# A change to a kernel

A Trainium2 kernel in Tile. Each change is traced through the code before it is run; then its result is given, and at the end why.

## The inputs

From the reference program:

~~~python
D_MODEL = 1024
BATCH = 1
SEQ = 1024
DEPTH = 1
GRID_W = 64
CTX_LEN = 256
D_MIX = D_MODEL
ML_HEADS = 4
ML_HEAD_DIM = 128
ML_WIDTH = ML_HEADS * ML_HEAD_DIM
HG_HEADS = 4
HG_HEAD_DIM = 128
HG_WIDTH = HG_HEADS * HG_HEAD_DIM
ML_COLS = 4 * ML_WIDTH + 4 * ML_HEADS
HG_COLS = 5 * HG_WIDTH
IN_COLS = ML_COLS + HG_COLS
CONV_W = 3
D_FF = 2816
ML_CHUNK = 64
HG_CHUNK = 32
N_MOD = 6
EPS = 1e-6
kernel_name = "hybrid_mlstm_hgrn2_convffn_prefix_block"
F32 = jnp.float32
_drawn_inputs = setup_inputs
def setup_inputs(seed: int = 0) -> dict:
    key = jax.random.key(seed)
    ks = jax.random.split(key, 24)
    nrm = lambda k, shape, s: jax.random.normal(k, shape, F32) * s
    L, D = DEPTH, D_MODEL
    gate_b = jnp.concatenate([
        nrm(ks[8], (L, ML_HEADS), 0.1),
        jnp.linspace(3.0, 6.0, ML_HEADS, dtype=F32)[None] + nrm(ks[9], (L, ML_HEADS), 0.1),
        nrm(ks[10], (L, ML_HEADS), 0.1),
        jnp.linspace(3.0, 6.0, ML_HEADS, dtype=F32)[None] + nrm(ks[11], (L, ML_HEADS), 0.1)], axis=-1)
    return {
        "x": nrm(ks[0], (BATCH, SEQ, D), 1.0),
        "c": nrm(ks[1], (BATCH, D), 1.0),
        "ctx": nrm(ks[2], (BATCH, CTX_LEN, D), 1.0),
        "c_ctx": nrm(ks[3], (D,), 1.0),
        "w_mod": nrm(ks[4], (L, D, N_MOD * D), D ** -0.5),
        "b_mod": nrm(ks[5], (L, N_MOD * D), 0.02),
        "norm1_w": 1.0 + nrm(ks[6], (L, D), 0.05),
        "w_in": nrm(ks[7], (L, D, IN_COLS), D ** -0.5),
        "mlstm_gate_b": gate_b,
        "mlstm_conv_w": nrm(ks[12], (L, CONV_W, CONV_W, 2 * ML_WIDTH), 1.0 / CONV_W),
        "mlstm_norm_w": 1.0 + nrm(ks[13], (L, ML_WIDTH), 0.05),
        "hgrn_lb_logits": nrm(ks[14], (2, L + 1, HG_WIDTH), 0.1),
        "hgrn_norm_w": 1.0 + nrm(ks[15], (L, HG_WIDTH), 0.05),
        "w_out": nrm(ks[16], (L, D_MIX, D), D_MIX ** -0.5),
        "norm2_w": 1.0 + nrm(ks[17], (L, D), 0.05),
        "w_up": nrm(ks[18], (L, D, 2 * D_FF), D ** -0.5),
        "ffn_conv_w": nrm(ks[19], (L, CONV_W, CONV_W, 2 * D_FF), 1.0 / CONV_W),
        "w_down": nrm(ks[20], (L, D_FF, D), D_FF ** -0.5),
        "final_norm_w": 1.0 + nrm(ks[21], (D,), 0.05),
    }
def setup_inputs(seed=0):
    import zlib
    import numpy as np
    out = dict(_drawn_inputs(seed))
    spreads = {}
    factors = {'ctx': 3.131,
     'norm1_w': 2.676,
     'mlstm_norm_w': 13.486,
     'hgrn_lb_logits': 8.0,
     'hgrn_norm_w': 3.017,
     'norm2_w': 4.051}
    for name, (base, spread) in spreads.items():
        noise = np.random.default_rng([zlib.crc32(name.encode()), seed]).standard_normal(out[name].shape)
        drawn = base * np.exp(spread * noise) if base else spread * noise
        out[name] = __import__('jax').numpy.asarray(drawn.astype(out[name].dtype))
    for name, factor in factors.items():
        out[name] = (out[name] * factor).astype(out[name].dtype)
    return out
~~~

## The kernel

This version passes the check below. Parts that the changes do not touch are left out, as marked.

~~~python
import itertools
import math
from contextlib import ExitStack
import concourse.bass as bass
import concourse.tile as tile
from concourse import bass_utils, mybir
from concourse._compat import with_exitstack
F32 = mybir.dt.float32
F32R = mybir.dt.float32r
I32 = mybir.dt.int32
AF = mybir.ActivationFunctionType
ALU = mybir.AluOpType
PSUM = bass.MemoryType.PSUM
DRAM = bass.MemoryType.DRAM
P = 128
D = 1024
KD = D // P
T = 1024
TC = 256
TA = T + TC
NCX = TC // P
NLT = T // P
# ... lines 23 to 28 left out
EPS = 1e-6
# ... lines 30 to 70 left out
def kernel_body(ctx: ExitStack, tc: tile.TileContext, A: dict, out: bass.AP):
    nc = tc.nc
    ms_cm = tc.manual_schedule(engines={mybir.EngineType.PE})
    ms_cm.__enter__()
    V, S, G, PE, SY = nc.vector, nc.scalar, nc.gpsimd, nc.tensor, nc.sync
# ... lines 76 to 83 left out
    def take(units, n):
        for _ in range(n):
            next(units, None)
# ... lines 87 to 92 left out
    SY.dma_start(out=cst, in_=A["cst"])
# ... lines 94 to 104 left out
    neghalf = cst[:, P + 89:P + 96]
# ... lines 106 to 110 left out
    scd = dp.tile([1, D], F32, name="scd")
    x1d = [dp.tile([P, D], F32, name=f"x1d{i}") for i in range(NLT)]
    def split_weights(src, eng=None, big=None):
        st = wp.tile([P, 8 * P], F32, name="wst", bufs=3)
        SY.dma_start(out=st, in_=src)
        halves = []
        for i in range(2):
# ... lines 118 to 122 left out
            halves.append((wh, wl))
        return halves
    hp_cm = pool("h", side="left")
    hp = hp_cm.__enter__()
# ... lines 127 to 139 left out
    vp = vp_cm.__enter__()
# ... lines 141 to 149 left out
    act_cm = tc.manual_schedule(engines={mybir.EngineType.Activation, mybir.EngineType.SP, mybir.EngineType.DVE,
                                         mybir.EngineType.Pool})
    act_cm.__enter__()
# ... lines 153 to 155 left out
    SY.dma_start(out=crow, in_=A["crow"])
    sel = sp.tile([P, 2], F32, name="sel")
    SY.dma_start(out=sel, in_=A["lmask0"][:, 0:2])
# ... lines 159 to 161 left out
    scb = [vp.tile([P, D], F32, name="scl"), sp.tile([P, D], F32, name="scb")]
    xk = [hp.tile([P, TA], F32, name=f"x{k}", tag=f"hl{k + 1}")[:, TC:TA] for k in range(KD - 1)]
    xk.append(stage("x7", 0))
# ... lines 165 to 173 left out
    for k in range(KD):
        SY.dma_start(out=xk[k], in_=A["xcT"][k * P:(k + 1) * P, TC:TA])
    for k in range(KD):
        for g, gs in enumerate(x7g):
            if k == 0:
                S.activation(ssq[g], xk[k][:, gs], AF.Square)
            elif k == KD - 1 or g == 0:
                w_ = gs if k == KD - 1 else slice(0, T)
                n_ = w_.stop - w_.start
                sq = sp2.tile([P, T], F32, name="sq", tag="ld", bufs=8)
                S.activation(sq[:, 0:n_], xk[k][:, w_], AF.Square)
            if k:
                V.tensor_tensor(ssq[g], ssq[g], sq[:, 0:512] if k == KD - 1 else sq[:, gs], op=ALU.add)
# ... lines 187 to 191 left out
    V.tensor_scalar(b1, bmod[:, 8:16], 1.0, None, op0=ALU.add)
    def row_rstd(src, m):
# ... lines 194 to 198 left out
        V.tensor_scalar(ms[:, 0:m], ss[:, 0:m], 1.0 / D, EPS, op0=ALU.mult, op1=ALU.add)
        G.tensor_tensor(rr[:, 0:m], ms[:, 0:m], neghalf[:, 0:m], op=ALU.pow)
# ... lines 201 to 210 left out
    def sh_load(k):
        modw["h", k] = sp2.tile([P, KD, P], F32, name="wsh", tag="ld", bufs=8)
        SY.dma_start(out=modw["h", k], in_=A["wsh"][k].rearrange("p (a c) -> p a c", a=KD))
    def sc_load(k):
        modw["c", k] = sp2.tile([P, D], F32, name="wsc", bufs=8)
        SY.dma_start(out=modw["c", k], in_=A["wsc"][D + k * P:D + (k + 1) * P, :])
# ... lines 217 to 226 left out
    def mod_out(k):
        V.tensor_scalar(modc[k][0], modw["p", k][:, P:P + 2], bmod[:, k:k + 1], None, op0=ALU.add)
    def mod_scale(k, j):
        aj = modc[k][1][:, j:j + 1]
        w = modw["c", k]
        V.scalar_tensor_tensor(w if j else stage("junk", 2), w, 1.0, scb[j], op0=ALU.mult, op1=ALU.mult, accum_out=aj)
        V.tensor_scalar(aj, aj, b1[:, k:k + 1], n1w[:, k:k + 1], op0=ALU.add, op1=ALU.mult)
# ... lines 234 to 242 left out
    def h_hi(k, j):
# ... lines 244 to 248 left out
        S.activation(hi, x_, AF.Identity, bias=sh[:, j:j + 1], scale=a1[:, j:j + 1])
        S.activation(x_, x_, AF.Identity, bias=sh[:, j:j + 1], scale=a1[:, j:j + 1])
    def h_lo(k, j):
# ... lines 252 to 255 left out
        if j == 0:
            V.scalar_tensor_tensor(lo, x_, modc[k][0][:, 0:1], raw(hi), op0=ALU.add, op1=ALU.subtract)
        else:
            V.tensor_tensor(lo, x_, raw(hi), op=ALU.subtract)
    def ctx_load():
        xc = [stage(f"xc{i}", 4 - i).rearrange("p (k t) -> p k t", k=4) for i in range(2)]
        cx["x"] = [xc[k // 4][:, k % 4, :] for k in range(KD)]
        for i in range(2):
            SY.dma_start(out=xc[i], in_=A["xcT"][4 * i * P:4 * (i + 1) * P, 0:TC].rearrange("(k p) t -> p k t", p=P))
    def ctx_square():
        cx["s"] = sp.tile([P, TC], F32, name="ssqc")
        for k in range(KD):
            x_ = cx["x"][k]
            if k == 0:
                S.activation(cx["s"], x_, AF.Square)
            else:
                sq = sp2.tile([P, TC], F32, name="sqc")
                S.activation(sq, x_, AF.Square)
                V.tensor_tensor(cx["s"], cx["s"], sq, op=ALU.add)
            yield
    def w_load(src, u):
        st = wp.tile([P, 8 * P], F32, name="wst", bufs=3)
        SY.dma_start(out=st, in_=src[u])
        return st
    def w_split(st, eng):
        hs_ = []
        for i in range(2):
# ... lines 283 to 287 left out
            hs_.append((wh, wl))
# ... lines 289 to 299 left out
    def mod2_tile(i, st=False, sc=None):
        w = sp2.tile([P, D], F32, name="wsc", bufs=8) if st else wp.tile([P, D], F32, name="wst", bufs=3)
        SY.dma_start(out=w, in_=A["wmod2"][i * P:(i + 1) * P, :])
        with tc.high_priority(offset=-HPM):
            V.scalar_tensor_tensor(w, w, 1.0, scb[0] if sc is None else sc, op0=ALU.mult, op1=ALU.mult,
                                     accum_out=mod2[:, i:i + 1])
# ... lines 306 to 308 left out
    lord = [(f, k) for f, k in zip(LOADS[::2], map(int, LOADS[1::2]))]
    def load(*upto):
        while lord:
            f, k = lord.pop(0)
            if f == "w":
                wvs.append(w_load(wv, k))
# ... lines 315 to 339 left out
    SY.dma_start(out=wgr, in_=A["wgt"].rearrange("p (a c) -> p a c", a=KD))
# ... lines 341 to 347 left out
    po = dict(zip(LAT0, [pls[0][:, 0:512], pls[0][:, 512:1024], pls[1][:, 0:512], pls[1][:, 512:1024], pc_tile("pv2")]))
    csq = ctx_square()
    order = [*range(KD // 2, KD), *range(KD // 2)]
    for k in range(KD):
# ... lines 352 to 364 left out
        if k == KD - 2:
            take(csq, NC0)
    load("w", 3)
    SY.dma_start(out=scd, in_=scb[0][0:1, :])
# ... lines 369 to 372 left out
    take(csq, KD - NC0)
    split(G)
    pls = [pl_tile("pv0"), pl_tile("pv1")]
    po = dict(zip([*LAT1, *CTX], [pls[0][:, 0:512], pls[0][:, 512:1024], pc_tile("pv2"), pls[1][:, 0:512], pls[1][:, 512:1024]]))
# ... lines 377 to 381 left out
    for k in range(KD):
# ... lines 383 to 391 left out
        mod_scale(order[k], 1)
# ... lines 393 to 395 left out
        if k in CTXH:
            h_ctx(order[4 * CTXH.index(k):4 * CTXH.index(k) + 4])
# ... lines 398 to 413 left out
    for i, k in enumerate(order):
# ... lines 415 to 419 left out
        if i == 3:
            wvs.append(w_load(A["wvhg"], 0))
# ... lines 422 to 434 left out
    act_cm.__exit__(None, None, None)
    act_cm = tc.manual_schedule(engines={mybir.EngineType.Activation})
    act_cm.__enter__()
# ... lines 438 to 441 left out
    def inproj_mm(halves, pl, pc):
        outs = [(pl[0], TC, TC + 512), (pl[1], TC + 512, TA)]
        if pc is not None:
            outs.append((pc, 0, TC))
        for k in range(KD):
# ... lines 447 to 452 left out
            yield
    TT = list(range(NCX, NCH)) + list(range(NCX))
    def mod2_finish():
        V.tensor_tensor(mod2, mod2, bmod[:, 16:48], op=ALU.add)
        V.scalar_tensor_tensor(a2, a2, 1.0, n2w, op0=ALU.add, op1=ALU.mult)
# ... lines 458 to 464 left out
    def tok_round(src, rnd, eng=None, mods=None, alt=False, nxt=None):
        po = list(two(pl_tile("pv0")))
# ... lines 467 to 472 left out
        for u in range(4):
            halves = nxt
            for kk in range(2):
                k = 2 * u + kk
                wh, wl = halves[kk]
                for i in range(5):
# ... lines 479 to 483 left out
                    yield
# ... lines 485 to 496 left out
    def filler(units, flips, slots):
        acc = [0.0, 0]
        def fill(n):
            acc[0] += n
            acc[1] += 1
            if flips is not None and acc[1] in slots:
                next(flips, None)
            while acc[0] >= 1.0:
                next(units, None)
                acc[0] -= 1.0
        return fill
    def zz_units(h, halves=None):
        st = {}
        nxt = [halves or split_weights(A["wcm"][CMO["zf"] + h], V)]
        def units():
            pc = pc_tile(f"pc{h}")
            for j, kind in enumerate(("zf", "zb")):
# ... lines 514 to 517 left out
                for k, _u in enumerate(inproj_mm(hv_, two(pl), pcs)):
                    if k == 1 and j == 0:
                        nxt.append(split_weights(A["wcm"][CMO["zb"] + h], V))
                    yield
# ... lines 522 to 526 left out
    hv = hv_cm.__enter__()
    vhg = [hv.tile([P, 512], F32, name=f"vhg{t}") for t in range(NCH)]
    def head_norm(hs, g, work, eng):
        s8 = work.tile([P, NLT], F32, name="s8", tag="s8")
        r8 = work.tile([P, NLT], F32, name="r8", tag="r8")
        g4 = slice(4 * g, 4 * g + 4)
        for c in range(4 * g, 4 * g + 4):
            sq = work.tile([P, P], F32, name="junk", tag="junk")
            S.activation(sq, hs[:, c, :], AF.Square, accum_out=s8[:, c:c + 1])
        V.tensor_scalar(s8[:, g4], s8[:, g4], 1.0 / P, EPS, op0=ALU.mult, op1=ALU.add)
        G.tensor_tensor(r8[:, g4], s8[:, g4], neghalf[:, 0:4], op=ALU.pow)
        eng.tensor_tensor(hs[:, g4, :], hs[:, g4, :], r8[:, g4].unsqueeze(2).to_broadcast([P, 4, P]), op=ALU.mult)
    def head_flip(hs, g, nwcol, mo, gated):
# ... lines 540 to 545 left out
        else:
            S.activation(mo[:, gs], pt, AF.Copy, scale=nwcol)
# ... lines 548 to 550 left out
    def lower_bounds():
        SY.dma_start(out=lbl, in_=A["lbl"].rearrange("p (a b c) -> p a b c", a=2, b=2))
        V.tensor_tensor(lbm, lbl[:, :, 0, :], lbl[:, :, 1, :], op=ALU.max)
        V.tensor_tensor(lbl, lbl, lbm.unsqueeze(2).to_broadcast([P, 2, 2, H]), op=ALU.subtract)
        S.activation(lbl, lbl, AF.Exp)
        V.tensor_tensor(lbm, lbl[:, :, 0, :], lbl[:, :, 1, :], op=ALU.add)
        V.reciprocal(lbm, lbm)
        V.tensor_tensor(lb, lbl[:, :, 0, :], lbm, op=ALU.mult)
        V.tensor_scalar(lbm, lb, -1.0, 1.0, op0=ALU.mult, op1=ALU.add)
    with ExitStack() as es:
# ... lines 561 to 564 left out
        SY.dma_start(out=mmask, in_=A["mmask"].rearrange("p (a b) -> p a b", a=2))
        convw = ml.tile([P, 8, 9], F32, name="convw")
        SY.dma_start(out=convw, in_=A["mlcw"].rearrange("p (a b) -> p a b", a=8))
        pass
        tasks = []
        acc = [0.0, 0.0]
        def work(n):
            acc[1] += n
            while acc[1] >= 1.0 and tasks:
                try:
                    next(tasks[0])
                    acc[1] -= 1.0
                except StopIteration:
                    tasks.pop(0)
            if not tasks:
                acc[1] = 0.0
# ... lines 581 to 590 left out
        orders = [list(range(NCH)), [1, 0] + list(range(NCH - 1, 1, -1))]
        def gate_math(units):
# ... lines 593 to 595 left out
            SY.dma_start(out=trif, in_=A["tri"].rearrange("p (a b) -> p a b", a=2))
# ... lines 597 to 599 left out
            V.tensor_tensor(g03, g03, gk3[:, :, 0:16], op=ALU.add)
# ... lines 601 to 609 left out
            S.activation(Fa, Fa, AF.Exp, scale=-1.0)
# ... lines 611 to 614 left out
            take(units, GF[1])
# ... lines 616 to 623 left out
            take(units, GF[2])
# ... lines 625 to 636 left out
            take(units, GF[3])
# ... lines 638 to 641 left out
            for step in range(NCH):
                for d in range(2):
# ... lines 644 to 646 left out
                    V.tensor_tensor(MN[:, d, c, :], MN[:, d, c, :], BL[:, d, c, :], op=ALU.add)
# ... lines 648 to 651 left out
            take(units, GF[4])
# ... lines 653 to 657 left out
            SY.dma_start(out=gd, in_=cm)
            take(units, GF[5])
            gtp = sc_tile("gtp")
            PE.matmul(gtp[:, 0:P], cm, ident, start=True, stop=True)
            V.tensor_tensor(flat(EM), B, gtp[:, 0:P], op=ALU.add)
            S.activation(flat(EM), flat(EM), AF.Exp, scale=-1.0)
            V.tensor_scalar(flat(EM), flat(EM), 1.0 / QS, None, op0=ALU.mult)
            for d in range(2):
                cs = slice(0, NCH)
                V.tensor_tensor(BL[:, d, cs], BL[:, d, cs], MN[:, d, cs], op=ALU.subtract)
                V.tensor_tensor(WS[:, d, cs], U[:, d, cs], BL[:, d, cs], op=ALU.add)
                V.tensor_tensor(DEC[:, d, cs], M[:, d, cs], BL[:, d, cs], op=ALU.add)
# ... lines 670 to 672 left out
        def conv_img(acc, src, wcol, kset=None):
            a3 = acc.rearrange("p (r c) -> p r c", c=GW)
            s3 = src.rearrange("p (r c) -> p r c", c=GW)
            S.activation(acc, src, AF.Copy, scale=wcol(4))
            yield
            for dy in (0, -1, 1):
                for dx in (-1, 0, 1):
                    if dy == 0 and dx == 0:
                        continue
                    if (dy, dx) != (0, -1):
                        yield
                    r0, r1 = max(0, -dy), GH - max(0, dy)
                    c0, c1 = max(0, -dx), GW - max(0, dx)
                    V.scalar_tensor_tensor(
                        a3[:, r0:r1, c0:c1], s3[:, r0 + dy:r1 + dy, c0 + dx:c1 + dx],
                        wcol((dy + 1) * 3 + dx + 1), a3[:, r0:r1, c0:c1], op0=ALU.mult, op1=ALU.add)
        def conv_row(acc, src, n, wcol):
            S.activation(acc, src, AF.Copy, scale=wcol(4))
            V.scalar_tensor_tensor(acc[:, 1:n], src[:, 0:n - 1], wcol(3), acc[:, 1:n], op0=ALU.mult, op1=ALU.add)
            V.scalar_tensor_tensor(acc[:, 0:n - 1], src[:, 1:n], wcol(5), acc[:, 0:n - 1], op0=ALU.mult, op1=ALU.add)
        def ml_units(h):
# ... lines 694 to 701 left out
            def units():
                for j, (kind, with_ctx) in enumerate(specs):
# ... lines 704 to 706 left out
                    for k, _u in enumerate(inproj_mm(halves, two(pl), pc)):
                        if k == 1 and j < 2:
                            nxt.append(sp_(j + 1))
                        if k == KD - 1:
# ... lines 711 to 713 left out
                            else:
                                tasks.append(t_)
                        yield
            return units(), st
        def ml_k(h, pl, pc, st):
# ... lines 719 to 721 left out
            yield from conv_img(kt[:, TC:TA], pl, wk)
            conv_row(kt[:, 0:TC], pc, TC, wk)
            yield
# ... lines 725 to 730 left out
            yield
        def ml_q(h, pl, pc, st):
# ... lines 733 to 735 left out
            yield from conv_img(qt, pl, wq)
            sq = ml4.tile([P, T], F32, name="msq", tag="w4")
            S.activation(sq, qt, AF.Sigmoid)
            G.tensor_tensor(qt, qt, sq, op=ALU.mult)
            yield
        def ml_o(h, pl, pc, st):
# ... lines 742 to 744 left out
            yield
        def ml_prep(h, qt):
            Wt = []
            Qs = []
            for d in range(2):
                g4 = ml4.tile([P, NLT, P], F32, name="g4", tag="w4")
                SY.dma_start(out=g4, in_=gdv[h, d * 16 + NCX:d * 16 + NCH, :].partition_broadcast(P))
                w4 = ml4.tile([P, NLT, P], F32, name="w4t", tag="w4")
                V.tensor_tensor(w4, g4, mmask[:, d, :].unsqueeze(1).to_broadcast([P, NLT, P]), op=ALU.max)
                for c in range(NLT):
                    S.activation(w4[:, c, :], w4[:, c, :], AF.Exp, scale=-1.0, bias=U[:, d, NCX + c, h:h + 1])
                G.tensor_tensor(g4, g4, M[:, d, NCX:NCH, h:h + 1].to_broadcast([P, NLT, P]), op=ALU.subtract)
                S.activation(g4, g4, AF.Exp, scale=-1.0)
                V.tensor_tensor(g4, g4, qt.rearrange("p (c t) -> p c t", c=NLT), op=ALU.mult)
                Wt.append(w4)
                Qs.append(g4)
            return Wt, Qs
        def ml_scan(h, cur, fill, rate, pre):
# ... lines 763 to 775 left out
            def update_(d, Cst, c, first, eng=None):
# ... lines 777 to 783 left out
                else:
                    V.scalar_tensor_tensor(Cn, Cst, DEC[:, d, c, h:h + 1], st[:, 0:P + 1], op0=ALU.mult, op1=ALU.add)
                return Cn
            def lead(d):
                Cs = []
                for i in range(NCX + 1):
                    Cs.append(update(d, Cs[-1] if Cs else None, orders[d][i], i == 0, V if LE[d] == "V" else G))
# ... lines 791 to 793 left out
            with tc.high_priority(offset=HPP):
                Wt, Qs = pre or ml_prep(h, qt)
# ... lines 796 to 806 left out
            hs = ml4.tile([P, NLT, P], F32, name="hs", tag="w4")
            for d in range(2):
                order = orders[d]
                Cs = lead(1) if d else Cs0
                lat = order[NCX:]
                groups = [lat[0:3], lat[3:6], lat[6:8]]
                for grp in groups:
# ... lines 814 to 817 left out
                    for c in grp:
                        j = c - lo
                        i = order.index(c)
                        PE.matmul(ndv[:, j, :], Wt[d][:, c - NCX, :], vml[c][:, h, :], start=True, stop=False)
                        PE.matmul(ndv[:, j, :], Qs[d][:, c - NCX, :], Cs[i - 1], start=False, stop=True)
                        if i + 1 < NCH - 1:
                            Cs.append(update(d, Cs[-1], order[i + 1], False))
                        fill(rate)
                    hpc = tc.high_priority(offset=HPD)
                    hpc.__enter__()
# ... lines 828 to 836 left out
                    else:
                        for j in range(n):
                            V.scalar_tensor_tensor(hs[:, l0 + j, :], ndv[:, j, 0:P], dn[:, j, :], hs[:, l0 + j, :],
                                                   op0=ALU.mult, op1=ALU.add)
                    hpc.__exit__(None, None, None)
# ... lines 842 to 844 left out
        def ml_flip(h, hs, sg):
            for g in range(2):
                head_flip(hs, g, mlnw[:, h:h + 1], sg, True)
                yield
            SY.dma_start(out=mixd[h], in_=sg)
        units, cur = ml_units(0)
        def busy(units, n):
            for j, _u in enumerate(units):
# ... lines 853 to 855 left out
                yield
        units = itertools.chain(vhg_round(0, nxt), busy(units, 3))
        gate_math(units)
        act_cm.__exit__(None, None, None)
        run(units)
        rnd1 = busy(vhg_round(1), 0.5)
        take(rnd1, 36)
        work(1000)
        pre = ml_prep(0, cur["q"])
        run(rnd1)
        flips = None
        for h in range(H):
# ... lines 868 to 876 left out
            hs_ = ml_scan(h, cur, fill, RL if last else (R0 if h == 0 else R1), pre)
            pre = None
# ... lines 879 to 890 left out
    vp_cm.__exit__(None, None, None)
    sgp_cm = pool("sg", bufs=3, side="right")
    sgp = sgp_cm.__enter__()
    with ExitStack() as es:
# ... lines 895 to 901 left out
        SY.dma_start(out=lmask, in_=A["lmask"].rearrange("p (a b) -> p a b", a=5))
        lmask0 = hg.tile([P, 32], F32, name="lmask0")
        SY.dma_start(out=lmask0, in_=A["lmask0"])
        def q_evac(st, pls):
            QQ = hg2.tile([P, 2, T], F32, name="QQ")
# ... lines 907 to 911 left out
        def q_units(h, st, after):
            halves = split_weights(A["wcm"][CMO["hq"] + h], V)
            def units():
                pl = two(pl_tile(f"pl_hq{h}"))
                for k, _u in enumerate(inproj_mm(halves, pl, None)):
# ... lines 917 to 920 left out
                    yield
            return units()
        def hg_units(h):
            st = {}
            hold = []
            qu = q_units(h, st, lambda: hold.append(split_weights(A["wcm"][CMO["zf"] + h], V)))
            def units():
                yield from qu
                zu, zst = zz_units(h, hold[0])
                st.update(zst)
                for _u in zu:
                    st.update(zst)
                    yield
            return units(), st
        def hg_gates(h, st, KK, FF, d):
            for X, sgn in ((FF, 1.0), (KK, -1.0)):
                for (c0, c1, src) in ((0, TC, st[d][0]), (TC, TA, st[d][1])):
                    S.activation(X[:, d, c0:c1], src, AF.Sigmoid, scale=sgn)
                if sgn > 0:
                    G.tensor_scalar(X[:, d, :], X[:, d, :], lbm[:, d, h:h + 1], lb[:, d, h:h + 1], op0=ALU.mult, op1=ALU.add)
# ... lines 941 to 944 left out
        def qview(QQ, ci, o, n, Bl):
            return bass.AP(QQ.tensor, QQ.offset + ci * P + o,
                           [list(QQ.ap[0]), [2 * Bl, n // (2 * Bl)], [T + Bl, 2], [1, Bl]])
        lefts = []
        def hg_scan(h, KK, FF, QQ, fill, RT, done):
            Ad = hg.tile([P, NLT, HB], F32, name="Ad")
            Tps = [None, None]
            for l in range(-1, NLEV):
                Bl = 1 << max(l, 0)
                for g in range(2):
# ... lines 955 to 957 left out
                    if l < 5:
                        ks = slice(TC + g * 512, TC + (g + 1) * 512)
                        X = hg2.tile([P, 512], F32, name="X")
                        if l < 0:
                            V.tensor_tensor(X, KK[:, 0, ks], KK[:, 1, ks], op=ALU.add)
                        else:
                            src = bass.AP(KK.tensor, KK.offset + TC + g * 512,
                                          [list(KK.ap[0]), [2 * Bl, 512 // (2 * Bl)], [TA + Bl, 2], [1, Bl]])
# ... lines 966 to 1000 left out
                    kv = bass.AP(KK.tensor, KK.offset + c0, [list(KK.ap[0]), [TA + Bl, 2], [2 * Bl, nk], [1, Bl]])
                    tk = bass.AP(FF.tensor, FF.offset + c0 + Bl, [list(FF.ap[0]), [TA - Bl, 2], [2 * Bl, nk], [0, Bl]])
                    V.tensor_tensor(kv, kv, tk, op=ALU.mult)
                    nq = 512 // (2 * Bl)
                    for d in range(2):
                        qv = bass.AP(QQ.tensor, QQ.offset + (1 - d) * T + g * 512 + (1 - d) * Bl,
                                     [list(QQ.ap[0]), [2 * Bl, nq], [1, Bl]])
                        tq = bass.AP(FF.tensor, FF.offset + d * TA + TC + g * 512 + d * Bl,
                                     [list(FF.ap[0]), [2 * Bl, nq], [0, Bl]])
# ... lines 1010 to 1015 left out
            At = hg.tile([P, NLT, P], F32, name="At")
# ... lines 1017 to 1021 left out
            SS = hg.tile([P, 2, NLT, P], F32, name="SS")
            vs = slice(h * P, (h + 1) * P)
            prev = [None, None]
            orders = [list(range(NCH)), [1, 0] + list(range(NCH - 1, 1, -1))]
            for g in range(3):
                idx = list(range(4 * g, min(4 * g + 4, NCH - 1)))
                n = len(idx)
                KTs = []
                for d in range(2):
# ... lines 1031 to 1037 left out
                    KTs.append(KT)
# ... lines 1039 to 1042 left out
                for d in range(2):
# ... lines 1044 to 1048 left out
                    hpc.__enter__()
                    for jj, i in enumerate(idx):
# ... lines 1051 to 1055 left out
                        else:
                            V.scalar_tensor_tensor(dst, prev[d], tot[:, d, c:c + 1], sj, op0=ALU.mult, op1=ALU.add)
                        prev[d] = dst
                    hpc.__exit__(None, None, None)
            return At, SS
        def hg_out(h, QQ, At, SS, mid=iter(())):
            vs = slice(h * P, (h + 1) * P)
            hs = hg.tile([P, NLT, P], F32, name="hs")
# ... lines 1064 to 1076 left out
        def hg_flip(h, hs):
            mo = hg.tile([P, T], F32, name="mo", tag="At")
            for g in range(2):
                head_flip(hs, g, hgnw[:, h:h + 1], mo, False)
                yield
            SY.dma_start(out=mixd[4 + h], in_=mo)
        def gate_units(h, sg):
            halves = split_weights(A["wcm"][CMO["hg"] + h], V)
            pl = pl_tile(f"pl_hg{h}")
            for k, _u in enumerate(inproj_mm(halves, two(pl), None)):
# ... lines 1087 to 1089 left out
                yield
# ... lines 1091 to 1093 left out
        SY.dma_start(out=sc2, in_=scd.partition_broadcast(P))
        def with_mods(units, steps):
            for j, _u in enumerate(units):
# ... lines 1097 to 1099 left out
                yield
        hs = None
        for h in range(H):
# ... lines 1103 to 1108 left out
            QQ = stt["q"]
# ... lines 1110 to 1112 left out
            else:
# ... lines 1114 to 1116 left out
                for i in range(H):
                    sgs.append(sgp.tile([P, T], F32, name="sg") if i < 3 else hg2.tile([P, T], F32, name="sg3", tag="QQ"))
                    seq.append(gate_units(i, sgs[i]))
# ... lines 1120 to 1123 left out
            def done():
                for _ in units:
                    pass
                if h == H - 1:
                    hp_cm.__exit__(None, None, None)
                    opp_cm = pool("op", side="left")
                    lefts.append((opp_cm, opp_cm.__enter__()))
# ... lines 1131 to 1141 left out
        def mix_load(k):
            st = opp.tile([P, T], F32, name="mst", bufs=2)
            SY.dma_start(out=st, in_=mixd[k])
# ... lines 1145 to 1167 left out
        def out_first():
# ... lines 1169 to 1171 left out
            yield
            for k in range(KD):
# ... lines 1174 to 1189 left out
                if k == FLIP + 2:
                    g1bc = opp.tile([P, D], F32, name="g1bc")
                    bcast_cols(g1bc, mod2[:, 0:KD], pts)
                    pts.append(g1bc)
                out_k(accs, k, halves)
                yield
            pts.append(nxt)
# ... lines 1197 to 1202 left out
    sgp_cm.__exit__(None, None, None)
    hv_cm.__exit__(None, None, None)
    h2_cm = pool("h2", side="right")
    h2p = h2_cm.__enter__()
    h2h = [h2p.tile([P, T], F32R, name=f"h2h{k}") for k in range(KD)]
    h2l = [h2p.tile([P, T], F32R, name=f"h2l{k}") for k in range(KD)]
    with ExitStack() as es:
        o2 = es.enter_context(pool("o2", bufs=2, side="right"))
        def out_x1(accs):
            x1s = {}
            for t, po in accs.items():
                x1 = o2.tile([P, D], F32, name="x1", bufs=3)
# ... lines 1215 to 1222 left out
        def out_norm(x1s, eng):
            prev = None
            for t, x1 in list(x1s.items()) + [(None, None)]:
                if t is not None:
                    xt = o2.tile([P, D], F32, name="xt", bufs=5)
                    SY.dma_start(out=xt, in_=A["x"][t * P:(t + 1) * P, :])
                    eng.tensor_tensor(x1, x1, xt, op=ALU.add)
                    SY.dma_start(out=x1d[t], in_=x1)
                    s1 = o2.tile([P, 2], F32, name="s1", bufs=4)
                    S.activation(xt, x1, AF.Square, accum_out=s1[:, 0:1])
                    G.tensor_scalar(s1[:, 0:1], s1[:, 0:1], 1.0 / D, EPS, op0=ALU.mult, op1=ALU.add)
                    G.tensor_tensor(s1[:, 1:2], s1[:, 0:1], neghalf[:, 0:1], op=ALU.pow)
                if prev is not None:
                    xt_, x1_, s1_, t_ = prev
                    S.activation(xt_, x1_, AF.Copy, scale=s1_[:, 1:2])
# ... lines 1238 to 1240 left out
                yield
        def norm_t(xn, tps):
            grp = list(xn)
# ... lines 1244 to 1246 left out
            for k0 in range(0, KD, per):
# ... lines 1248 to 1252 left out
                for k in range(k0, k0 + per):
                    tv = tb[:, (k - k0) * n:(k - k0 + 1) * n]
                    S.activation(h2h[k][:, ts_], tv, AF.Identity, bias=sh2[:, k:k + 1], scale=a2[:, k:k + 1])
                    tmp = o2.tile([P, 384], F32, name="ntmp")
                    with tc.high_priority(offset=HPN):
                        V.tensor_scalar(tmp[:, 0:n], tv, a2[:, k:k + 1], sh2[:, k:k + 1], op0=ALU.mult, op1=ALU.add)
                        V.tensor_tensor(h2l[k][:, ts_], tmp[:, 0:n], raw(h2h[k][:, ts_]), op=ALU.subtract)
                yield
        ms_cm.__exit__(None, None, None)
        ms_cm = tc.manual_schedule(engines={mybir.EngineType.PE, mybir.EngineType.Activation})
        ms_cm.__enter__()
        xn = out_x1(accs)
        for grp in ((3, 4, 5), (6, 7)):
# ... lines 1266 to 1269 left out
            for k in range(KD):
                halves = wq.pop(0)
                if k + 2 < KD:
                    wq.append(wout_halves(k + 2, k % 3 == 0, G if k in PW else V))
                elif k + 1 < KD:
                    wq.append(wout_halves(0) if grp[0] == 3 else split_weights(A["wup"][0], V))
                elif grp[0] == 3:
                    wq.append(wout_halves(1))
# ... lines 1278 to 1293 left out
        wq.append(split_weights(A["wup"][NF], G))
        next(chain)
        next(chain)
        for ct in (0, NF):
# ... lines 1298 to 1300 left out
            early.append((pl, halves))
# ... lines 1302 to 1306 left out
    opp_cm.__exit__(None, None, None)
    ms_cm.__exit__(None, None, None)
# ... lines 1309 to 1316 left out
    g2bc = Gp.tile([P, D], F32, name="g2bc")
    with ExitStack() as es:
# ... lines 1319 to 1323 left out
        SY.dma_start(out=fcw, in_=A["ffcw"].rearrange("p (a b) -> p a b", b=9))
        def up(ct):
            j, b = ct % NF, ct // NF
            if j == 0:
                return early[b][0]
            halves = split_weights(A["wup"][ct])
            pl = big_tile(2 * j + b, "pu")
            for g in range(2):
                up_half(pl, halves, g)
            return pl
        def conv2(acc, src, wcol):
            a3 = acc.rearrange("p (r c) -> p r c", c=GW)
            s3 = src.rearrange("p (r c) -> p r c", c=GW)
            S.activation(acc, src, AF.Copy, scale=wcol(4))
            for dy in (0, -1, 1):
                for dx in (-1, 0, 1):
                    if dy == 0 and dx == 0:
                        continue
                    r0, r1 = max(0, -dy), GH - max(0, dy)
                    c0, c1 = max(0, -dx), GW - max(0, dx)
                    V.scalar_tensor_tensor(
                        a3[:, r0:r1, c0:c1], s3[:, r0 + dy:r1 + dy, c0 + dx:c1 + dx],
                        wcol((dy + 1) * 3 + dx + 1), a3[:, r0:r1, c0:c1], op0=ALU.mult, op1=ALU.add)
        pst = {}
        def g_pool(j):
            return Gp if j < NGL else Gr
        def down_ops(c, dh, kind):
            if c % 2 == 0:
                st = wp.tile([P, 2, 512], F32, name="wst", bufs=3)
                SY.dma_start(out=st, in_=A["wdown"][dh, c // 2].rearrange("p (a b) -> p a b", a=2))
                pst["s"] = st
                if kind == 2:
                    pst["w"] = [g_pool(c - NF + NL + i).tile([P, 2, 512], F32R, name="wd", tag=f"G{c - NF + NL + i}")
                                for i in range(2)]
            src = pst["s"][:, c % 2, :]
            if kind == 2:
                wh, wl = [w[:, c % 2, :] for w in pst["w"]]
                gh, gl = [g_pool(j).tile([P, T], F32R, name="gd", tag=f"G{j}")
                          for j in range(NL + 2 * (c - NF + NL), NL + 2 * (c - NF + NL) + 2)]
            else:
                wh = wp.tile([P, 512], F32R, name="wh", bufs=4)
                wl = wp.tile([P, 512], F32R, name="wl", bufs=4)
                if kind:
                    gh, gl = [lo.tile([P, T], F32R, name="gd", tag=f"L{2 * (c % 2) + i}") for i in range(2)]
                else:
                    gh = Gr.tile([P, T], F32R, name="gh")
                    gl = Gr.tile([P, T], F32R, name="gl")
            S.copy(wh, src)
            G.tensor_tensor(wl, src, raw(wh), op=ALU.subtract)
            S.copy(gh, Gt[c])
            (G if dh == 0 and c < 3 else V).tensor_tensor(gl, Gt[c], raw(gh), op=ALU.subtract)
            return gh, gl, wh, wl
        def up_src(ct, last):
            pl = up(ct)
            if not last:
                return pl
            src = fp.tile([P, T], F32, name="src", tag="cb")
            S.copy(src, pl)
            return src
        for j in range(NF):
            if j < len(MOVE):
                for k in MOVE[j]:
                    SY.dma_start(out=raw(low[0][k]), in_=raw(h2h[k]))
                    SY.dma_start(out=raw(low[1][k]), in_=raw(h2l[k]))
            if j == len(MOVE) + 1:
                h2h[:], h2l[:] = low
                h2_cm.__exit__(None, None, None)
                Gr = ctx.enter_context(pool("Gr", side="right"))
                Gt.extend(Gr.tile([P, T], F32, name=f"G{i}") for i in range(NGL, NF))
            if j == NF - 1:
                pre0 = down_ops(0, 0, 0)
            pl = up_src(j, j == NF - 1)
            conv2(Gt[j], pl, lambda i: fcw[:, j, i:i + 1])
            S.activation(Gt[j], Gt[j], AF.Silu)
            pl = up_src(NF + j, j == NF - 1)
            cb = fp.tile([P, T], F32, name="cb", tag="cb")
            conv2(cb, pl, lambda i: fcw[:, NF + j, i:i + 1])
            G.tensor_tensor(Gt[j], Gt[j], cb, op=ALU.mult)
    dn_ = ctx.enter_context(pool("dn", bufs=2, side="right"))
    d1 = ctx.enter_context(pool("d1", bufs=1, side="right"))
    fnw = d1.tile([P, D], F32, name="fnw")
    SY.dma_start(out=fnw, in_=A["fnw"].partition_broadcast(P))
# ... lines 1406 to 1412 stand in the diff
        pp = [big_tile(i, "pd") for i in range(NLT // 2)]
        po = [pp[t % 4][:, (t // 4) * 512:(t // 4 + 1) * 512] for t in range(NLT)]
        def part(c, last, dh=dh):
            return down_ops(c, dh, 2 if last else 1)
        def mm(t, c, gh, gl, wh, wl):
            ts_ = slice(t * P, (t + 1) * P)
            for pi, (x, w) in enumerate(((gh, wh), (gh, wl), (gl, wh))):
                PE.matmul(po[t], x[:, ts_], w,
                          start=(c == 0 and pi == 0), stop=(c == NF - 1 and pi == 2))
        n = NF - NL * dh
        for c in range(n):
            if dh == 0 and 6 <= c < 6 + NLT:
                SY.dma_start(out=ys[c - 6], in_=x1d[c - 6])
# ... lines 1426 to 1431 stand in the diff
        def evac(t):
            if not yt:
                pair = lo.tile([P, T], F32, name="ytmp", tag=f"L{next(slots)}")
                yt.extend((pair[:, 0:512], pair[:, 512:1024]))
            tmp = yt.pop(0)
            V.tensor_tensor(tmp, po[t], g2bc[:, ds_], op=ALU.mult)
            return tmp
        def acc(t, tmp):
# ... lines 1440 to 1466 stand in the diff
                mm(t, n + i, *ops)
            cur = (t, acc(t, evac(t)))
# ... lines 1469 to 1475 stand in the diff
    f = np.float32
    x = np.asarray(inp["x"])[0]
    ctx = np.asarray(inp["ctx"])[0]
    w_in = np.asarray(inp["w_in"])[0]
    w_mod = np.asarray(inp["w_mod"])[0]
    b_mod = np.asarray(inp["b_mod"])[0]
    hb = 4 * 512 + 16
    colsets = []
    for base in (0, 512, 1536, hb, hb + 512, hb + 1024, hb + 2048):
        for i in range(4):
            colsets.append(w_in[:, base + i * 128: base + (i + 1) * 128])
    pack = lambda w: np.ascontiguousarray(w.reshape(KD, P, P).transpose(1, 0, 2).reshape(P, KD * P))
    tokpack = lambda w: np.ascontiguousarray(w.reshape(4, 2, P, 512).transpose(0, 2, 1, 3).reshape(4, P, 1024))
    col = lambda v: np.ascontiguousarray(v.reshape(-1, P).T)
    w_up = np.asarray(inp["w_up"])[0]
    p = np.arange(P)
    s, t = p[:, None], p[None, :]
    lm = []
    for l in range(5):
        same = (s >> (l + 1)) == (t >> (l + 1))
        opp = ((s >> l) & 1) != ((t >> l) & 1)
        lm.append((same & opp).astype(np.int32).reshape(4, 32, 4, 32)[np.arange(4), :, np.arange(4), :].reshape(P, 32))
    mm = [np.where(s <= t, -BIG, BIG).astype(f), np.where(s >= t, -BIG, BIG).astype(f)]
    tri = [(s <= t).astype(f), (s >= t).astype(f)]
    w1 = w_mod[:, :2048].reshape(KD, P, 2, KD, P)
    cwpack = lambda w, n: np.ascontiguousarray(w.reshape(9, n, P).transpose(2, 1, 0).reshape(P, n * 9))
    lbl = np.asarray(inp["hgrn_lb_logits"]).reshape(2, 2, 4, P).transpose(3, 0, 1, 2).reshape(P, 16)
    cvec = np.stack([np.asarray(inp["c"])[0], np.asarray(inp["c_ctx"])])
    return {
        "x": np.ascontiguousarray(x),
        "xcT": np.ascontiguousarray(np.concatenate([ctx, x], axis=0).T),
        "wsh": np.ascontiguousarray(w1[:, :, 0].transpose(2, 1, 0, 3).reshape(KD, P, KD * P)),
        "wsc": np.ascontiguousarray(w_mod[:, :2048].T),
        "crow": np.ascontiguousarray(cvec),
        "wmod2": np.ascontiguousarray(w_mod[:, 2048:].T),
        "cst": np.ascontiguousarray(np.concatenate([
            np.eye(P, dtype=f), col(b_mod), col(np.asarray(inp["norm1_w"])[0]), col(np.asarray(inp["norm2_w"])[0]),
            col(np.asarray(inp["mlstm_norm_w"])[0]), col(np.asarray(inp["hgrn_norm_w"])[0]),
            cvec.reshape(16, P).T, np.concatenate([np.asarray(inp["mlstm_gate_b"])[0], np.zeros(P - 16, f)])[:, None],
            np.full((P, 7), -0.5, f)],
            axis=1)),
        "wgt": np.ascontiguousarray(w_in[:, 2048:2064].reshape(KD, P, 16).transpose(1, 0, 2).reshape(P, KD * 16)),
        "wcm": np.stack([pack(np.ascontiguousarray(c)) for c in colsets]),
        "wvml": tokpack(np.ascontiguousarray(w_in[:, 1024:1536])),
        "wvhg": tokpack(np.ascontiguousarray(w_in[:, hb + 1536:hb + 2048])),
        "mlcw": cwpack(np.asarray(inp["mlstm_conv_w"])[0], 8),
        "ffcw": cwpack(np.asarray(inp["ffn_conv_w"])[0], 2 * NF),
        "lbl": np.ascontiguousarray(lbl),
        "wout": np.ascontiguousarray(np.asarray(inp["w_out"])[0]),
        "wup": np.stack([pack(np.ascontiguousarray(w_up[:, i * P:(i + 1) * P])) for i in range(2 * NF)]),
        "wdown": np.ascontiguousarray(np.asarray(inp["w_down"])[0].reshape(NF // 2, 2, P, 2, 512).transpose(3, 0, 2, 1, 4)
                                      .reshape(2, NF // 2, P, 1024)),
        "fnw": np.ascontiguousarray(np.asarray(inp["final_norm_w"])[None]),
        "tri": np.ascontiguousarray(np.concatenate(tri, axis=1)),
        "mmask": np.ascontiguousarray(np.concatenate(mm, axis=1)),
        "lmask0": np.ascontiguousarray(np.tile(np.eye(32, dtype=f), (4, 1))),
        "lmask": np.ascontiguousarray(np.concatenate(lm, axis=1)),
    }
def kernel(**inputs):
    import numpy as _np
    import concourse.bacc as _bacc
    import concourse.tile as _tile
    from concourse import mybir as _mybir
    from concourse.bass_utils import run_bass_kernel_spmd as _run
    nc = _bacc.Bacc("TRN2", target_bir_lowering=False, num_devices=1)
    arrays, args = {}, {}
    for name, a in host_layout(inputs).items():
        arrays[f"in_{name}_dram"] = a
        args[name] = nc.dram_tensor(f"in_{name}_dram", a.shape, _mybir.dt.from_np(a.dtype), kind="ExternalInput").ap()
    o = nc.dram_tensor("out_0_dram", (T, D), F32, kind="ExternalOutput").ap()
    with _tile.TileContext(nc) as tc:
        kernel_body(tc, args, o)
    r = _run(nc, [arrays], core_ids=[0])
    return r.results[0]["out_0_dram"].reshape(1, T, D)
~~~

## The check

Each version is built for the chip and then run in the instruction-level simulator with its race detector on. The run must end, and the outputs must be finite and agree with the reference within bounds. A version can fail by a data race, a semaphore race, a deadlock, NaN or inf, wrong values, a read of memory that it has not written, or a refusal by the build. The simulator fills memory that was never written with NaN and refuses most reads of bytes that still belong to an earlier tile. Tile gives a tile its slot at its first write; tiles of one tag take their slots in the order in which the code first writes them, while other ready work may be reordered; a deadlock over slots is found when the kernel is built.

## Change 1, to the kernel above

~~~diff
--- before.py
+++ after.py
@@ -1406,7 +1406,7 @@
     ms_cm = tc.manual_schedule(engines={mybir.EngineType.PE})
     ms_cm.__enter__()
     ys = [lo.tile([P, D], F32, name=f"y{t}", tag=f"L{4 + t}") for t in range(NLT)]
-    s0 = d1.tile([P, NLT, 2], F32, name="s0")
+    s0 = d1.tile([P, NLT, 4], F32, name="s0")
     pre = [pre0]
     for dh in range(2):
         ds_ = slice(dh * 512, (dh + 1) * 512)
@@ -1426,6 +1426,11 @@
             ops = pre.pop(0) if pre else part(c, False)
             for t in (0, 4, 1, 5, 2, 6, 3, 7):
                 mm(t, c, *ops)
+            if dh and c + 2 < n:
+                pre.append(part(c + 2, False))
+                take(late[0], 2)
+                if c > 3:
+                    take(late[1], 1)
         rest = [part(c, True) for c in range(n, NF)]
         yt = []
         slots = itertools.cycle(range(12, 16))
@@ -1440,27 +1445,41 @@
             y = ys[t][:, ds_]
             V.tensor_tensor(y, y, tmp, op=ALU.add)
             sq = dn_.tile([P, 512], F32, name="fsq")
-            S.activation(sq, y, AF.Square, accum_out=s0[:, t, dh:dh + 1])
+            S.activation(sq, y, AF.Square, scale=D ** -0.5, accum_out=s0[:, t, dh:dh + 1])
             return y
         if dh == 0:
             order = (0, 4, 1, 5, 2, 6, 3, 7)
+            ms_cm.__exit__(None, None, None)
+            ms_cm = tc.manual_schedule(engines={mybir.EngineType.PE, mybir.EngineType.DVE, mybir.EngineType.Activation,
+                                                mybir.EngineType.Pool})
+            ms_cm.__enter__()
+            pre = [part(0, False, 1)]
             tmps = [evac(t) for t in order]
-            pre = [part(c, False, 1) for c in range(2)]
-            for t, tmp in zip(order, tmps):
-                y = acc(t, tmp)
-                G.tensor_tensor(y, y, fnw[:, ds_], op=ALU.mult)
+            pre.append(part(1, False, 1))
+            def sums(todo, acc=acc):
+                for t, tmp in todo:
+                    acc(t, tmp)
+                    yield
+            def scaled(fs=fnw[:, ds_]):
+                for t in order:
+                    y = ys[t][:, 0:512]
+                    G.tensor_scalar(s0[:, t, 0:1], s0[:, t, 0:1], 1.0, EPS, op0=ALU.mult, op1=ALU.add)
+                    G.tensor_tensor(y, y, fs, op=ALU.mult)
+                    yield
+            late = (sums(list(zip(order, tmps))), scaled())
             continue
-        def final(t, y):
-            rs = dn_.tile([P, 2], F32, name="rs")
-            G.tensor_tensor(rs[:, 0:1], s0[:, t, 0:1], s0[:, t, 1:2], op=ALU.add)
-            G.tensor_scalar(rs[:, 0:1], rs[:, 0:1], 1.0 / D, EPS, op0=ALU.mult, op1=ALU.add)
-            G.tensor_tensor(rs[:, 1:2], rs[:, 0:1], neghalf[:, 0:1], op=ALU.pow)
-            S.activation(ys[t][:, 0:512], ys[t][:, 0:512], AF.Copy, scale=rs[:, 1:2])
-            V.scalar_tensor_tensor(y, y, rs[:, 1:2], fnw[:, ds_], op0=ALU.mult, op1=ALU.mult)
-            SY.dma_start(out=out[t * P:(t + 1) * P, :], in_=ys[t])
-        ms_cm.__exit__(None, None, None)
-        ms_cm = tc.manual_schedule(engines={mybir.EngineType.PE, mybir.EngineType.DVE})
-        ms_cm.__enter__()
+        def final(t, y, one=True):
+            G.tensor_tensor(s0[:, t, 3:4], s0[:, t, 0:1], s0[:, t, 1:2], op=ALU.add)
+            rs = dn_.tile([P, 1], F32, name="rs")
+            G.tensor_tensor(rs, s0[:, t, 3:4], neghalf[:, 0:1], op=ALU.pow)
+            S.activation(ys[t][:, 0:512], ys[t][:, 0:512], AF.Copy, scale=rs)
+            if not one:
+                S.dma_start(out=out[t * P:(t + 1) * P, 0:512], in_=ys[t][:, 0:512])
+            V.scalar_tensor_tensor(y, y, rs, fnw[:, ds_], op0=ALU.mult, op1=ALU.mult)
+            if one:
+                SY.dma_start(out=out[t * P:(t + 1) * P, :], in_=ys[t])
+            else:
+                SY.dma_start(out=out[t * P:(t + 1) * P, 512:1024], in_=y)
         pend = None
         for t in range(NLT):
             for i, ops in enumerate(rest):
@@ -1469,7 +1488,7 @@
             if pend is not None:
                 final(*pend)
             pend = cur
-        final(*pend)
+        final(*pend, False)
     ms_cm.__exit__(None, None, None)
 def host_layout(inp):
     import numpy as np
~~~

### Trace

1. The diff, hunk by hunk.
 - `s0` grows from `[P, NLT, 2]` to `[P, NLT, 4]`: pool `d1`, bufs=1, 64 more bytes per partition.
 - In the `for c in range(n)` loop, `dh` = 1 now issues `part(c + 2, False)` ahead and steps two generators, `late[0]` twice and `late[1]` once when `c > 3`. This touches tags `L0` to `L3`, `wh`, `wl`, `wst`, `ys`, `s0`.
 - In `acc`, the Square gains `scale=D ** -0.5`. It still writes `s0[:, t, dh:dh + 1]`.
 - In the `dh == 0` branch, the manual schedule moves here with DVE, Activation and Pool. `part(0, False, 1)` precedes the evacuations and `part(1, False, 1)` follows them. The accumulation and the `fnw` scaling become generators `sums` and `scaled`, held in `late`.
 - `final` uses `s0[:, t, 3:4]`, a one-column `rs`, and a split store for the last token tile.
 - The last call becomes `final(*pend, False)`.

2. The `scale` in the Square. The Trainium skill's ScalarE page gives ACTIVATE as `func(scale * in + bias)`, so the accumulator receives the sum of (y/32)^2, which is sum(y^2)/1024. The mean is taken there, and `1.0 / D` disappears later. EPS is added once, in `scaled`, to column 0. Column 3 is then column 0 plus column 1, giving mean plus EPS. As arithmetic this is consistent if column 0 holds the first half and column 1 the second.

3. Slots of the early parts. `down_ops` with kind 1 takes tags `L{2 * (c % 2) + i}`. Part 0 takes L0 and L1, part 1 takes L2 and L3. In `dh` = 1, at c = 0, `mm` on part 0 is issued for all eight t and only then is part 2 created, on L0 and L1. At c = 1, part 3 takes L2 and L3 after the part 1 matmuls. `wh` and `wl` have four buffers, and two or three are live. Does `pre.pop(0)` return the right part? At c = 0 it is part 0, at c = 1 part 1, at c = 2 part 2, in order. The condition `c + 2 < n` stops at part n-1, and `rest` starts at n. `pst["s"]` is refilled at even c and read at odd c in creation order 0, 1, 2, 3. No cycle shows here.

4. Temporaries of the first half. `tmps = [evac(t) for t in order]` makes four pairs on L12 to L15, two halves each, and reads PSUM at that point with `dh` = 0. The halves are held until `sums` consumes them: two per trip at c = 0, 1, 2, 3, eight in total. The second half's own `evac` calls come after the c loop, so reuse of L12 waits only on adds already issued. That closes the question of slots for them.

5. What does `sums` write when it is stepped? `def sums(todo, acc=acc)` binds the function object `acc` from the first trip. The body of that `acc` is:
 `y = ys[t][:, ds_]`
 `V.tensor_tensor(y, y, tmp, op=ALU.add)`
 `S.activation(sq, y, AF.Square, scale=D ** -0.5, accum_out=s0[:, t, dh:dh + 1])`
 Its printed header is `def acc(t, tmp):`, with no defaults for `ds_` or `dh`. Both are locals of `kernel_body`, assigned by `for dh in range(2):` and `ds_ = slice(dh * 512, (dh + 1) * 512)`. A nested function reads such names from the shared cell when called. `part` has `dh=dh` in its header, and `scaled` takes `fs=fnw[:, ds_]`, evaluated at definition; `acc` has neither. Binding `acc` as a default fixes which function is called, not the cells it reads.

6. Running it. In the trip `dh` = 0, creating `sums(...)` executes no body, because it is a generator, and `continue` follows. In the trip `dh` = 1, `ds_` becomes slice(512, 1024) before the c loop. At c = 0, `take(late[0], 2)` runs `acc(0, tmp)` and `acc(4, tmp)`: the adds go into `ys[0][:, 512:1024]` and `ys[4][:, 512:1024]`, and the accumulators go to `s0[:, 0, 1:2]` and `s0[:, 4, 1:2]`. At c = 3 the pair is t = 3 and t = 7, to `s0[:, 3, 1:2]` and `s0[:, 7, 1:2]`. After that every column 1 is written and no column 0 is.

7. Who writes column 0 before its first read? At c = 4, `take(late[1], 1)` runs `scaled` with t = 0:
 `G.tensor_scalar(s0[:, t, 0:1], s0[:, t, 0:1], 1.0, EPS, op0=ALU.mult, op1=ALU.add)`
 It reads `s0[:, 0, 0:1]`. `s0` is a new tile from `d1`, no memset of it is printed, and the only column writers are `acc` (column `dh`, always 1 now), `scaled` itself, and `final` (column 3). No `acc` call happens with `dh` = 0: the removed loop `y = acc(t, tmp)` was the one that did. So the read finds bytes never written under `s0`. It is in straight-line code and occurs on every schedule; scheduling cannot supply a missing write.

8. Consequences. Column 0, NaN or stale, would enter column 3, the power and the scale of every row. The first half's projection would also be summed into the second half's residual columns, while `ys[t][:, 0:512]` keeps only `x1d` times `fnw`. Those wrong values lie behind the unwritten read.

9. Remaining places. `rs` as `[P, 1]` feeds `scale=rs` and the pointer scalar of the Vector instruction, legal per-partition operands. Pool touches only `s0`, `rs`, `neghalf`, `ys` and `fnw`, all in SBUF, as the skill's PSUM rule for GpSimd requires. In the split store, the Activation queue sends columns 0:512 after the ACT scaling and the SP queue sends 512:1024 after the Vector scaling: disjoint DRAM ranges, with Tile tracking the tile dependencies.

10. Weighing. Slots, shapes and stores show no fault. The late reading of `ds_` and `dh` inside `acc` leaves `s0` column 0 unwritten, and the first Pool instruction of `scaled` reads it, before any wrong result reaches the output. NaN in the output would be the later form of the same fault. The forecast is a failure by a read of unwritten memory.

Verdict before the run: it reads memory that it has not written, or goes out of bounds (chance of passing: 4 in 100).

### Result

The version read memory that it had not written, or went out of bounds.

~~~text
RuntimeError: Attempt to read data for sbuf tensor s0_11029 (id: 1329) accessed memory that's potentially conflicting with
  - ntmp_7778 (line 1256, id: 1021)
~~~

## Trying a fix

Steps 5 to 7 found this fault: the refused read of `s0_11029` is column 0 in `scaled`, whose bytes still belong to `ntmp_7778` because the delayed `acc` uses `dh` = 1. Its header must fix both `ds_` and `dh`.

~~~diff
--- before.py
+++ after.py
@@ -1442,5 +1442,5 @@
             V.tensor_tensor(tmp, po[t], g2bc[:, ds_], op=ALU.mult)
             return tmp
-        def acc(t, tmp):
+        def acc(t, tmp, ds_=ds_, dh=dh):
             y = ys[t][:, ds_]
             V.tensor_tensor(y, y, tmp, op=ALU.add)
~~~

The delayed `acc` now adds into columns 0:512 and writes column 0 of `s0` by c = 3, before `scaled` reads it from c = 4. No space or instruction is added. Eight steps of `scaled` need `n` of at least 14, and `NL` is not printed; the run past the refused read is also untried. The early parts, temporaries and split store look consistent, so a pass is likely. Chance of passing: 89 in 100.

The patched version passed the check.

The pass confirms that binding `ds_` and `dh` in the header of `acc` removes the refused read and leaves the values within bounds; the patched version was not run on a chip. This cures the fault: it adds no wait and gives up no part of the change. The pass also agrees with the forecast's untested count, `n` of at least 14, which rests on left-out lines. No other printed place needs the same mend.

## Why change 1 failed

The deciding rule is Python's late binding: a nested function reads an enclosing local when it is called, and a generator's body runs only when it is stepped. Before the change, every `acc` call ran inside the trip that defined it, so both names still had that trip's values. A chip would be harmed too: by the code, the first half's products go to the wrong columns and the row scale is made from leftover bytes (not run).

The trace in hindsight. Steps 5 to 7 decided it: the names that `acc` reads at call time, the pairs taken at c = 0 to 3, and the first read of column 0 at c = 4.

Step 9 is false where it says "Pool touches only `s0`, `rs`, `neghalf`, `ys` and `fnw`": the early parts also run `G.tensor_tensor(wl, src, raw(wh), op=ALU.subtract)`. Those operands too are SBUF tiles, so no PSUM access follows.

The wrong columns of step 8 have the same cause, and the patched version does not have them. Its pass also bears out the slots of step 3 and the split store, in the simulator only.

To carry over. When a change moves a call made inside a loop into a generator that runs in a later trip, check every name that the called function reads from its enclosing scope and that the loop assigns anew: here the function needed `dh` and `ds_` bound at definition, as `part` already had for `dh`.
